# A change to a kernel

A Trainium2 kernel in raw Bass. Each change is traced through the code before it is run; then its result is given, and at the end why.

## The inputs

From the reference program:

~~~python
D_MODEL = 1024
BATCH = 1
SEQ = 2048
DEPTH = 2
MIX_WIDTH = D_MODEL
POOL_WINDOWS = (2, 4, 8, 16)
POOL_WIDTH = MIX_WIDTH // 2
POOL_GROUP = POOL_WIDTH // len(POOL_WINDOWS)
HGRN_WIDTH = MIX_WIDTH - POOL_WIDTH
HGRN_EXPAND = 128
HGRN_HEADS = HGRN_WIDTH // HGRN_EXPAND
HGRN_HEAD_I = HGRN_WIDTH // HGRN_HEADS
HGRN_FDIM = HGRN_HEADS * HGRN_EXPAND
HGRN_CHUNK = 64
EVEN_IN = POOL_WIDTH + 2 * HGRN_FDIM + HGRN_WIDTH + MIX_WIDTH
RWKV_HEAD = 64
RWKV_HEADS = MIX_WIDTH // RWKV_HEAD
DECAY_LORA = 64
ICL_LORA = 64
VALUE_LORA = 32
N_EVEN = (DEPTH + 1) // 2
N_ODD = DEPTH // 2
NORM_EPS = 1e-6
LNX_EPS = 64e-5
F32 = jnp.float32
kernel_name = "hybrid_pool_hgrn2_rwkv7_adaln"
_drawn_inputs = setup_inputs
def setup_inputs(seed: int = 0) -> dict:
    key = jax.random.key(seed)
    ks = iter(jax.random.split(key, 32))
    def nrm(shape, scale):
        return scale * jax.random.normal(next(ks), shape, F32)
    D, W = D_MODEL, MIX_WIDTH
    return {
        "x": nrm((BATCH, SEQ, D), 1.0),
        "c": nrm((BATCH, D), 1.0),
        "ada_w": nrm((DEPTH, D, 3 * D), D ** -0.5),
        "ada_b": nrm((DEPTH, 3 * D), 0.01),
        "pre_g": 1.0 + nrm((DEPTH, D), 0.05),
        "post_g": 1.0 + nrm((DEPTH, D), 0.05),
        "ev_w_in": nrm((N_EVEN, D, EVEN_IN), D ** -0.5),
        "ev_w_out": nrm((N_EVEN, W, D), W ** -0.5),
        "pool_w": nrm((N_EVEN, len(POOL_WINDOWS), POOL_GROUP, POOL_GROUP), POOL_GROUP ** -0.5),
        "pool_scale": 1.0 + nrm((N_EVEN, POOL_WIDTH), 0.1),
        "hgrn_lb_logits": nrm((N_EVEN, HGRN_FDIM), 0.5),
        "hgrn_onorm_g": 1.0 + nrm((N_EVEN, HGRN_WIDTH), 0.05),
        "rw_mu": jax.random.uniform(next(ks), (N_ODD, 6, D), F32),
        "rw_w_rkvz": nrm((N_ODD, 4, D, W), D ** -0.5),
        "rw_w0": jax.random.uniform(next(ks), (N_ODD, W), F32, -5.0, 0.0),
        "rw_w1": nrm((N_ODD, D, DECAY_LORA), D ** -0.5),
        "rw_w2": nrm((N_ODD, DECAY_LORA, W), 0.1 * DECAY_LORA ** -0.5),
        "rw_a0": nrm((N_ODD, W), 0.1),
        "rw_a1": nrm((N_ODD, D, ICL_LORA), D ** -0.5),
        "rw_a2": nrm((N_ODD, ICL_LORA, W), 0.1 * ICL_LORA ** -0.5),
        "rw_k_k": 0.85 + nrm((N_ODD, W), 0.05),
        "rw_k_a": 1.0 + nrm((N_ODD, W), 0.05),
        "rw_r_k": nrm((N_ODD, RWKV_HEADS, RWKV_HEAD), 0.1),
        "rw_lnx_g": 1.0 + nrm((N_ODD, W), 0.05),
        "rw_lnx_b": nrm((N_ODD, W), 0.01),
        "rw_w_out": nrm((N_ODD, W, D), W ** -0.5),
        "rw_v0": nrm((N_ODD - 1, W), 0.1),
        "rw_v1": nrm((N_ODD - 1, D, VALUE_LORA), D ** -0.5),
        "rw_v2": nrm((N_ODD - 1, VALUE_LORA, W), 0.1 * VALUE_LORA ** -0.5),
    }
def setup_inputs(seed=0):
    import zlib
    import numpy as np
    out = dict(_drawn_inputs(seed))
    spreads = {}
    factors = {'ada_b': 2.941,
     'rw_w1': 7.691,
     'rw_w2': 8.0,
     'rw_a0': 2.972,
     'rw_lnx_g': 3.032,
     'rw_lnx_b': 8.0}
    for name, (base, spread) in spreads.items():
        noise = np.random.default_rng([zlib.crc32(name.encode()), seed]).standard_normal(out[name].shape)
        drawn = base * np.exp(spread * noise) if base else spread * noise
        out[name] = jnp.asarray(drawn.astype(out[name].dtype))
    for name, factor in factors.items():
        out[name] = (out[name] * factor).astype(out[name].dtype)
    return out
~~~

## The kernel

This version passes the check below. Parts that the changes do not touch are left out, as marked.

~~~python
from contextlib import ExitStack
import concourse.bass as bass
import concourse.mybir as mybir
from concourse.alu_op_type import AluOpType as ALU
ACT = mybir.ActivationFunctionType
F32 = mybir.dt.float32
I32 = mybir.dt.int32
U8 = mybir.dt.uint8
ds = bass.ds
P = 128
D = 1024
KC = D // P
SEQ = 2048
TB = 512
JT = TB // P
HG = 4
RP = 8
NP = 6
HC = 128
LEVELS = 7
# ... lines 21 to 36 stand in the diff
BANKM = [("lo", 0), ("rk", 0)] + [x for v in range(SEQ // TB * RP)
                                  for x in [("bk", v)] + ([("rk", v + 1)] if v + 1 < SEQ // TB * RP else [])
                                  + ([("lo", (v + 3) // RP)] if (v + 3) % RP == 0 and v + 3 < SEQ // TB * RP else [])] \
    + [("var", SEQ // TB * RP - 1)]
def turn(order, what, v):
    return order.index((what, v))
# ... lines 43 to 59 left out
NU = NB * RP
LORA_SLOT = 0
OUT1_ORDER = [2, 0, 1, 3, 4, 5, 6, 7]
def slot_uses():
    uses = [[x for b in range(NB) for x in ([("hg", b, g) for g in range(HG)] if s < NP else []) + [("o0", b)]]
            for s in range(SLOTS)]
    for v in range(NU):
        b, p = v // RP, v % RP
        if p == 0:
            uses[0].append(("lo", b))
        for i, m in enumerate("krvz"):
            uses[i].append((m, v))
        for i, last in ((0, 2), (1, 2), (2, 1), (3, 1)):
            if b and p == last:
                uses[i].append(("o", b - 1))
    for i in range(4):
        uses[i].append(("o", NB - 1))
# ... lines 77 to 89 left out
    def wait(self, n=None):
# ... lines 91 to 96 left out
def build(nc, io, n_blocks=SEQ // TB):
    ctx = ExitStack()
    with ctx:
        def sb(name, shape, dt=F32):
            return ctx.enter_context(nc.sbuf_tensor(name, shape, dt))
        bank = [ctx.enter_context(nc.psum_tensor(f"bank{i}", [P, 512], F32)) for i in range(8)]
        MS, XB, UZ, YB = bank[4], bank[5], bank[6], bank[7]
        OB = bank[5]
        LV = [bank[6], bank[7]]
        IV = [bank[2], bank[3]]
# ... lines 107 to 120 left out
        ident64 = sb("ident64", [P, 64])
        cent64 = sb("cent64", [P, 64])
        umask = sb("umask", [P, 32], U8)
        r_Q = sb("r_Q", [P, 2, NCH * 64])
        ident = sb("ident", [P, 128])
# ... lines 126 to 142 left out
        h_uf, h_uq, h_vT, h_ugp, h_ugh = ([hview(TB) for _ in range(2)] for _ in range(5))
        h_U = [hview(16 + TB) for _ in range(2)]
        h_sq, h_sgp, h_e1, h_en, h_l2, h_k, h_cum = (hview(TB) for _ in range(7))
        h_D = [hview(TB) for _ in range(2)]
        h_Z = [hview(TB) for _ in range(2)]
        h_sc, h_ec, h_kd, h_kdT, h_pp, h_sqo, h_rn = (hview(TB) for _ in range(7))
# ... lines 149 to 175 left out
        r_AR = [rview(1024) for _ in range(2)]
        r_BK, r_BKt = rview(1024), rview(1024)
        r_Gs = [rview(2048) for _ in range(2)]
        r_VT = rview(TB)
        r_U, r_xs, r_pm = rview(64), rview(64), rview(64)
        xy_at = rpos[0]
        r_X = rview(TB)
        r_Y = [rview(TB) for _ in range(2)]
        r_bv = [rview(TB) for _ in range(2)]
        r_y, r_yd = rview(TB), rview(TB)
        r_z = [rview(TB) for _ in range(2)]
        r_sw, r_cs, r_av, r_k, r_v, r_r, r_ta, r_tb, r_km = (rview(TB) for _ in range(9))
        r_zs = r_pv = r_tb
        r_kn = r_k
        r_ec = [rview(NCH) for _ in range(2)]
# ... lines 191 to 203 left out
        m_ge = wring[:, 4, 512:640]
        m_le = wring[:, 4, 640:768]
        names = """su_rows su_post su_iota su_tr su_param su_csig su_cond su_lbe su_acc su_accd su_mm
        su_done passed own_dve own_act own_pool r_load h1 h1_save n_std n_xn n_tr n_ev_act n_ev_dve w2_in pw_in
        pw_free hp_ready hp_ev h_sig h_gate h_sp h_en h_enc h_l2 h_lsu h_k h_cum h_ec h_dif h_e h_z h_lv h_lvc h_dk h_ek
# ... lines 209 to 215 stand in the diff
        x_pre = [ctx.enter_context(nc.semaphore(f"x_pre{j}")) for j in range(JT)]
        x_out = [ctx.enter_context(nc.semaphore(f"x_out{j}")) for j in range(JT)]
        r_save = [ctx.enter_context(nc.semaphore(f"r_save{j}")) for j in range(JT)]
        w_in = [ctx.enter_context(nc.semaphore(f"w_in{s}")) for s in range(SLOTS)]
        w_used = [ctx.enter_context(nc.semaphore(f"w_used{s}")) for s in range(SLOTS)]
# ... lines 221 to 238 left out
        def gs_at(c, h):
            return ((2 * (c // 4) + h) * 4 + c % 4) * P
        def first(t, m):
            return t.rearrange("p (a x m) -> p a x m", x=2, m=m)[:, :, 0, :]
        def second(t, m):
            return t.rearrange("p (a x m) -> p a x m", x=2, m=m)[:, :, 1, :]
        def packed(t, m):
            return t.rearrange("p (a m) -> p a m", m=m)
        def half_of(h):
            return slice(64 * h, 64 * h + 64)
        @block.sync
        def _(sp):
            n_rows = 0
            for src, at, dst in (
# ... lines 253 to 263 left out
                sp.dma_start(dst[at:at + src.shape[0], :], src).then_inc(S["su_rows"], 16)
                n_rows += 1
            assert n_rows == 14
            for i in range(2 * KC):
# ... lines 268 to 270 left out
                if i % KC == 0:
                    if i:
                        sp.wait_ge(S["su_accd"], 1)
                    sp.dma_start(postb[i // KC], io["post_g"][i // KC:i // KC + 1, :].to_broadcast([P, D])).then_inc(S["su_post"], 16)
                    sp.dma_start(gpost[i // KC], io["ada_b"][i // KC:i // KC + 1, 2 * D:3 * D].to_broadcast([P, D])).then_inc(S["su_post"], 16)
# ... lines 276 to 388 left out
        def _(pe):
            pe.wait_ge(S["su_iota"], 6)
            pe.wait_ge(S["su_rows"], 14 * 16)
            pe.transpose(MS[:, 0:N_A], rowsA[0:N_A, :], ident[0:N_A, 0:N_A]).then_inc(S["su_tr"], 1)
            pe.transpose(XB[:, 0:N_B], rowsB[0:N_B, :], ident[0:N_B, 0:N_B]).then_inc(S["su_tr"], 1)
# ... lines 394 to 434 left out
            def hgrn_mix(b, g):
# ... lines 436 to 451 left out
                for n in range(LEVELS + 1):
# ... lines 453 to 456 left out
                    for c in range(JT):
                        cc = slice(c * HC, (c + 1) * HC)
# ... lines 459 to 465 left out
                pe.matmul(MS[:, :], poolw[:, :], h_pp, start=True, stop=True).then_inc(S["h_po"], 1)
# ... lines 467 to 469 left out
                for c in range(JT):
                    cc = slice(c * HC, (c + 1) * HC)
# ... lines 472 to 477 left out
                for c in range(JT):
                    cc = slice(c * HC, (c + 1) * HC)
# ... lines 480 to 486 left out
                    pe.matmul(MS[:, 0:HC], h_kdT[:, cc], h_vT[q][:, cc], start=True, stop=True).then_inc(S["h_sz"], 1)
# ... lines 488 to 490 left out
                pe.matmul(MS[:, :], ones[:, :], h_sqo, start=True, stop=True).then_inc(S["h_ss"], 1)
# ... lines 492 to 499 left out
            def out_proj(b, l, early=True):
                if l == 0:
                    pe.wait_ge(S["h_y"], 1 + (b + 1) * HG)
                else:
                    pe.wait_ge(S["r_done"], 1 + (b + 1) * RP)
# ... lines 505 to 523 left out
            def lora_down(B):
# ... lines 525 to 527 left out
                pe.wait_ge(S["ms_free"], turn(BANKM, "lo", B))
                w = wring[:, LORA_SLOT, :].rearrange("p (k e) -> p k e", k=KC)
                for k in range(KC):
                    pe.matmul(MS[0:64, :], w[:, k, 0:64], xmv[2][:, k, :], start=(k == 0), stop=(k == KC - 1))
                    mm = pe.matmul(MS[64:128, :], w[:, k, 64:128], xmv[3][:, k, :], start=(k == 0), stop=(k == KC - 1))
                mm.then_inc(S["ms_ready"], 1)
            def project(v, m, n0, n1):
                w = wring[:, m, :].rearrange("p (k e) -> p k e", k=KC)
                for k in range(n0, n1):
                    if k == 0:
                        if m == PROJ_Z:
                            pe.wait_ge(S["b1_free"], turn(BANK1, "z", v))
                        else:
                            pe.wait_ge(S["b0_free"], turn(BANK0, "krv"[m], v))
                        pe.wait_ge(w_in[m], (use(m, "krvz"[m], v) + 1) * 16)
                    if v % RP == 0:
                        pe.wait_ge(S["mx"], mix_at(v // RP, MIX_K + m) + k + 1)
                    mm = pe.matmul(bank[1 if m == PROJ_Z else 0][:, :], w[:, k, :], xmv[MIX_OF[m]][:, k, :],
                                   start=(k == 0), stop=(k == KC - 1))
                if n1 == KC:
                    mm.then_inc(S["b1_ready"] if m == PROJ_Z else S["b0_ready"], 1)
            def lora_up(v, i):
# ... lines 550 to 552 left out
                pe.wait_ge(S["b1_free"], turn(BANK1, "wa"[i], v))
                r = half_of(i)
                pe.matmul(bank[1][:, :], w2a2[r, v % 2, :], lora[r, :], start=True, stop=True).then_inc(S["b1_ready"], 1)
            def key_sum(v):
                pe.wait_ge(S["r_ksq"], v + 1)
                pe.wait_ge(S["b1_free"], turn(BANK1, "ks", v))
                pe.matmul(bank[1][:, :], blk[:, :], r_ta, start=True, stop=True).then_inc(S["b1_ready"], 1)
            def bonus_sum(v):
                pe.wait_ge(S["r_rk"], v + 1)
                pe.wait_ge(S["ms_free"], turn(BANKM, "rk", v))
                pe.matmul(MS[:, :], blk[:, :], r_ta, start=True, stop=True).then_inc(S["ms_ready"], 1)
            def variance(v):
                pe.wait_ge(S["y_sb"], v + 1)
                if v == NU - 1:
                    pe.wait_ge(S["ms_free"], turn(BANKM, "var", v))
                    pe.matmul(MS[:, :], blk[:, :], r_yd, start=True, stop=True).then_inc(S["ms_ready"], 1)
                else:
                    pe.wait_ge(S["b1_free"], turn(BANK1, "var", v))
                    pe.matmul(bank[1][:, :], blk[:, :], r_yd, start=True, stop=True).then_inc(S["b1_ready"], 1)
            def turn_values(v):
                pe.wait_ge(S["b0_free"], turn(BANK0, "v", v) + 1)
                for c in range(NCH):
                    for h in range(2):
                        r = half_of(h)
# ... lines 577 to 592 stand in the diff
                pe.wait_ge(S["bkt"], v)
                pe.wait_ge(S["ixy"], v * 2 * LV_INV)
                for c in range(NCH):
                    for h in range(2):
                        r = half_of(h)
                        mm = pe.matmul(SCORES[2 * (c // 4) + h][:, c % 4 * P:(c % 4 + 1) * P], r_BK[r, c * P:(c + 1) * P],
                                       r_AR[v % 2][r, c * P:(c + 1) * P], start=True, stop=True)
                        if c % 4 == 3:
# ... lines 601 to 640 stand in the diff
                    else:
                        e = 4 * len(EARLY_K[1])
                        out_early(n_blocks - 1, 1, e * (3 * c + gap) // (3 * NCH), e * (3 * c + gap + 1) // (3 * NCH))
# ... lines 644 to 650 stand in the diff
                    pe.wait_ge(S["bkt"], v + 1)
                    pe.wait_ge(S["ms_free"], turn(BANKM, "bk", v) + 1)
                    pe.wait_ge(S["y_sb"], v)
                    if v + 1 < NU:
                        pe.wait_ge(S["sc_free"], (v + 1) * 4 + 2)
# ... lines 656 to 672 stand in the diff
                mm.then_inc(S["ch_yv"], 1)
# ... lines 674 to 680 stand in the diff
                    mm = pe.matmul(YB[r, cc], r_U[s, :], G[s, g + 64:g + P], start=False, stop=True)
                mm.then_inc(S["y_ready"], 1)
                if c + 1 < NCH:
                    keys_values(c + 1)
                ahead(2)
            def quarter(v, x):
                if v < 0:
                    invert(0, INV_CUT[6 * x], INV_CUT[6 * x + 6])
# ... lines 689 to 691 left out
            def period(v):
                inv, pre = v + 1 < NU, v + 2 < NU
                if v < 0:
                    project(0, PROJ_V, 0, KC)
                    bonus_sum(0)
# ... lines 697 to 705 stand in the diff
                        pe.wait_ge(S["ms_free"], turn(BANKM, "bk", v) + 1)
                        pe.wait_ge(S["v_tok"], v + 1)
                        pe.wait_ge(S["bkt"], v + 1)
                        pe.wait_ge(S["y_sb"], v)
# ... lines 710 to 720 stand in the diff
                        variance(v - 1)
                    if inv:
                        bonus_sum(v + 1)
                        project(v + 1, PROJ_V, 5, 6)
                        scores(v + 1)
                        project(v + 1, PROJ_V, 6, KC)
                if not inv:
                    pe.wait_ge(S["b0_free"], turn(BANK0, "v", v) + 1)
                    pe.wait_ge(S["b1_free"], turn(BANK1, "var", v - 1) + 1)
                quarter(v, 0)
                if pre:
                    lora_up(v + 2, 0)
                    project(v + 2, PROJ_K, 0, KC)
                    lora_up(v + 2, 1)
                quarter(v, 1)
                if pre:
                    key_sum(v + 2)
                    project(v + 2, PROJ_R, 0, KC)
                quarter(v, 2)
                if inv:
                    project(v + 1, PROJ_Z, 0, KC)
                else:
                    pe.wait_ge(S["r_done"], 1 + v)
# ... lines 744 to 760 left out
            project(0, PROJ_K, 0, KC)
            lora_up(0, 1)
            key_sum(0)
            project(0, PROJ_R, 0, KC)
# ... lines 765 to 769 left out
        def _(act):
            own = Own(act, S["own_act"])
            act.wait_ge(S["su_tr"], 2)
            act.copy(PA[:, :], MS[:, 0:N_A]).then_inc(S["su_param"], 1)
            act.copy(PB[:, :], XB[:, 0:N_B]).then_inc(S["su_param"], 1)
# ... lines 775 to 803 left out
            def hgrn_evac(b, g, i):
# ... lines 805 to 810 left out
                act.copy(dst, bank[(NP * q + i) % 4][:, :]).then_inc(S["hp_ev"], 1)
# ... lines 812 to 842 left out
            def hgrn_act(b, g):
# ... lines 844 to 864 left out
                act.copy(h_kdT, MS[:, :]).then_inc(S["h_kdT"], 1)
# ... lines 866 to 874 left out
            def out_squares(b, l, gi):
                n0 = (l * n_blocks + b) * 8
                for j in GROUPS[gi]:
                    for n in (2 * j, 2 * j + 1):
                        act.wait_ge(S["op_ready"], n0 + n + 1)
# ... lines 880 to 897 left out
            def lora_act(B):
                act.wait_ge(S["ms_ready"], turn(BANKM, "lo", B) + 1)
                act.nop().then_inc(w_used[LORA_SLOT], 1)
                act.activation(lora[0:64, :], MS[0:64, :], ACT.Tanh).then_inc(S["lo_r"], 1)
                own(act.copy(lora[64:128, :], MS[64:128, :]))
                own.wait()
                act.nop().then_inc(S["lo_r"], 1)
                act.nop().then_inc(S["ms_free"], 1)
            def mix(B, kind, k0=0, k1=KC):
                for k in range(k0, k1):
                    if k == 0:
# ... lines 909 to 911 left out
                        if kind in (MIX_K, MIX_R):
                            act.wait_ge(S["ms_ready"], turn(BANKM, "lo", B) + 1)
                        elif B:
                            m = {MIX_W: "k", MIX_A: "r", MIX_V: "v", MIX_Z: "z"}[kind]
                            if m == "z":
                                act.wait_ge(S["b1_ready"], turn(BANK1, m, B * RP - 1) + 1)
                            else:
                                act.wait_ge(S["b0_ready"], turn(BANK0, m, B * RP - 1) + 1)
                    c = MIX_MU[kind] * KC + k
                    act.mul(xmv[MIX_TO[kind]][:, k, :], h_in[:, k, 1:1 + TB], omu[:, c:c + 1]).then_inc(S["mx_a"], 1)
            def project_evac(v, m):
                if m == PROJ_Z:
                    act.wait_ge(S["b1_ready"], turn(BANK1, "z", v) + 1)
                    act.nop().then_inc(w_used[m], 1)
                    act.wait_ge(S["r_done"], v)
                    act.copy(r_z[v % 2], bank[1][:, :]).then_inc(S["b1_free"], 1)
                    return
                act.wait_ge(S["b0_ready"], turn(BANK0, "krv"[m], v) + 1)
                act.nop().then_inc(w_used[m], 1)
                act.wait_ge(S["v_tr" if m == PROJ_V else "r_arbk"], v)
                act.copy((r_k, r_r, r_v)[m], bank[0][:, :]).then_inc(S["b0_free"], 1)
            def key_squares(v):
                act.wait_ge(S["b0_free"], turn(BANK0, "k", v) + 1)
                if v:
                    act.wait_ge(S["ms_ready"], turn(BANKM, "rk", v - 1) + 1)
                act.activation(r_ta, r_k, ACT.Square, scale=PB[:, v % RP + ROWS_B["k_k"]:v % RP + ROWS_B["k_k"] + 1]).then_inc(S["r_ksq"], 1)
            def lora_evac(v, i):
                act.wait_ge(S["b1_ready"], turn(BANK1, "wa"[i], v) + 1)
# ... lines 940 to 944 left out
            def gate(v):
                act.wait_ge(S["b1_free"], turn(BANK1, "z", v) + 1)
                act.wait_ge(S["r_arbk"], min(v + 2, NU))
                act.activation(r_zs, r_z[v % 2], ACT.Sigmoid).then_inc(S["r_sig"], 1)
            def y_copy(v):
                act.wait_ge(S["y_ready"], (v + 1) * NCH)
                act.wait_ge(S["r_done"], 1 + v)
                act.copy(r_y, YB[:, :])
                act.activation(r_yd, YB[:, :], ACT.Square).then_inc(S["y_sb"], 1)
            def turned(v):
                act.wait_ge(S["v_tr"], v + 1)
                act.copy(r_VT, XB[:, :]).then_inc(S["v_tok"], 1)
                act.wait_ge(S["ms_ready"], turn(BANKM, "bk", v) + 1)
                act.copy(r_BKt[:, 0:512], MS[:, :]).then_inc(S["ms_free"], 1)
# ... lines 959 to 970 stand in the diff
                        act.copy(xy[:, :, 256 * g:256 * g + 256].rearrange("p z (a x m) -> p z a x m", x=2, m=m)[:, :, :, 0, :],
                                 IV[g][:, 128:384].rearrange("p (z a m) -> p z a m", z=2, m=m)).then_inc(S["ixy"], 1)
                    else:
                        act.copy(second(r_Y[v % 2][:, 256 * g:256 * g + 256], m), packed(IV[g][:, 256:384], m))\
                            .then_inc(S["ixy"], 1)
            def quarter_act(v, x):
                if v < 0:
                    inverse_copies(0, INV_CUT[6 * x], INV_CUT[6 * x + 6])
                    return
                for c in range(2 * x, 2 * x + 2):
                    if c == 0:
                        act.wait_ge(S["r_arbk"], v + 1)
                    act.wait_ge(S["ch_m"], v * NCH + c)
                    act.mul(r_pm, Mall[:, v % RP, :], r_ec[v % 2][:, c:c + 1]).then_inc(S["ch_pm"], 1)
                    if v + 1 < NU:
                        inverse_copies(v + 1, INV_CUT[3 * c], INV_CUT[3 * c + 3])
            def period_act(v):
                inv, pre = v + 1 < NU, v + 2 < NU
                B = (v + 3) // RP
                first, second_ = v + 3 == B * RP and B < n_blocks, v + 2 == B * RP and 0 < B < n_blocks
# ... lines 991 to 1002 left out
                if v >= 1:
                    act.wait_ge(S["b1_ready"], turn(BANK1, "var", v - 1) + 1)
                    act.copy(r_yd, bank[1][:, :]).then_inc(S["b1_free"], 1)
                if inv:
                    project_evac(v + 1, PROJ_V)
# ... lines 1008 to 1022 left out
                if v >= 1:
                    act.wait_ge(S["b1_free"], turn(BANK1, "var", v - 1) + 1)
                    own(act.activation(r_yd, r_yd, ACT.Ln, bias=eps_lnx, scale=1.0 / RC))
# ... lines 1026 to 1028 left out
                if first:
# ... lines 1030 to 1036 left out
                if v >= 1:
                    act.activation(r_yd, r_yd, ACT.Exp, scale=-0.5).then_inc(S["r_var"], 1)
                if first:
                    mix(B, MIX_A)
                quarter_act(v, 3)
                if inv:
                    project_evac(v + 1, PROJ_Z)
                if first:
# ... lines 1045 to 1099 left out
            act.wait_ge(S["ms_ready"], turn(BANKM, "var", NU - 1) + 1)
            own(act.activation(r_yd, MS[:, :], ACT.Ln, bias=eps_lnx, scale=1.0 / RC))
            own.wait()
            act.nop().then_inc(S["ms_free"], 1)
            act.activation(r_yd, r_yd, ACT.Exp, scale=-0.5).then_inc(S["r_var"], 1)
# ... lines 1105 to 1109 left out
        def _(dve):
            own = Own(dve, S["own_dve"])
            V = dve
            def step(ins):
# ... lines 1114 to 1127 left out
            V.tensor_scalar(ident[:, :], m_x, 0.0, None, ALU.is_equal).then_inc(S["su_iota"], 3)
# ... lines 1129 to 1201 left out
            for sem in [S["hp_ev"], S["h_y"], S["h_pooled"], S["pw_free"], S["r_done"], S["w2_free"]] + w_used:
# ... lines 1203 to 1234 left out
            def hgrn_decays(b, g):
# ... lines 1236 to 1240 left out
                V.wait_ge(S["h_rst"], 1)
# ... lines 1242 to 1249 left out
            def hgrn(b, g):
# ... lines 1251 to 1258 left out
                def scores(n):
# ... lines 1260 to 1262 left out
                    if n == 0:
                        V.tensor_tensor(sc, lv, ident[:, None, :].to_broadcast([P, JT, HC]), ALU.mult).then_inc(S["h_lvc"], 1)
# ... lines 1265 to 1292 left out
                V.tensor_tensor(dv, cv, cv[:, :, HC - 1:HC].to_broadcast([P, JT, HC]), ALU.subtract).then_inc(S["h_dk"], 1)
# ... lines 1294 to 1311 left out
                for c in range(JT):
                    V.wait_ge(S["h_sz"], U * JT + c + 1)
                    V.wait_ge(S["h_s"], U * (JT + 1) + c + 1)
                    V.scalar_tensor_tensor(out=Scur[:, :], in0=Scur[:, :], scalar=h_ec[:, c * HC + HC - 1:c * HC + HC],
                                           in1=MS[:, 0:HC], op0=ALU.mult, op1=ALU.add).then_inc(S["h_s"], 1)
# ... lines 1317 to 1322 left out
            def residual(b, l, gi):
# ... lines 1324 to 1326 left out
                for j in range(j0, j1):
# ... lines 1328 to 1331 left out
                    for h in range(2):
# ... lines 1333 to 1336 left out
                        step(V.scalar_tensor_tensor(out=t, in0=bank[n][:, :], scalar=stat[:, 1, 8 + j:9 + j], in1=gpost[l][:, hh],
# ... lines 1338 to 1352 left out
            def cv(t):
                return t.rearrange("p (c t) -> p c t", t=RC)
            def rwkv_scan(v):
                V.wait_ge(S["b1_free"], turn(BANK1, "w", v) + 1)
                step(V.tensor_tensor_scan(r_cs, reset64[:, :], r_sw, 0.0, ALU.mult, ALU.add))
                V.tensor_tensor(r_sw, r_cs, r_sw, ALU.subtract).then_inc(S["r_scan"], 1)
            def rwkv_key(v):
                V.wait_ge(S["b1_free"], turn(BANK1, "a", v) + 1)
                V.wait_ge(S["b0_free"], turn(BANK0, "k", v) + 1)
                step(V.tensor_scalar(r_km, r_av, par("k_a", v), omka[:, v % RP:v % RP + 1], ALU.mult, ALU.add))
                own(V.tensor_tensor(r_km, r_km, r_k, ALU.mult))
                V.wait_ge(S["b1_ready"], turn(BANK1, "ks", v) + 1)
# ... lines 1365 to 1368 left out
            def rwkv_rates(v):
                V.wait_ge(S["r_rs"], v + 1)
                step(V.scalar_tensor_tensor(out=r_kn, in0=r_k, scalar=par("k_k", v), in1=r_tb, op0=ALU.mult, op1=ALU.mult))
                V.nop().then_inc(S["k_used"], 1)
                own(V.tensor_tensor(r_av, r_kn, r_av, ALU.mult))
                V.wait_ge(S["b0_free"], turn(BANK0, "r", v) + 1)
                V.scalar_tensor_tensor(out=r_ta, in0=r_r, scalar=par("r_k", v), in1=r_km, op0=ALU.mult, op1=ALU.mult)\
                    .then_inc(S["r_rk"], 1)
            def rwkv_operands(v):
                V.wait_ge(S["r_dec"], v + 1)
                if v:
                    V.wait_ge(S["ms_ready"], turn(BANKM, "bk", v - 1) + 1)
                    V.wait_ge(S["bk_tr"], v)
                ar, bk = (t.rearrange("p (c x t) -> p c x t", x=2, t=RC) for t in (r_AR[v % 2], r_BK))
                own.wait()
                own(V.tensor_copy(r_ec[v % 2][:, :, None], cv(r_cs)[:, :, RC - 1:RC]))
                own(V.scalar_tensor_tensor(out=ar[:, :, 0, :], in0=cv(r_kn), scalar=-1.0, in1=cv(r_sw), op0=ALU.mult, op1=ALU.mult))
                own(V.tensor_tensor(ar[:, :, 1, :], cv(r_r), cv(r_cs), ALU.mult))
                for h in range(2):
                    r = half_of(h)
                    own(V.tensor_tensor(bk[r, :, h, :], cv(r_km)[r], cv(r_pv)[r], ALU.mult))
                    own(V.tensor_tensor(bk[r, :, 1 - h, :], cv(r_av)[r], cv(r_pv)[r], ALU.mult))
                own.wait()
                V.nop().then_inc(S["r_arbk"], 1)
            def rwkv_masks(v):
                G, Y = r_Gs[v % 2], r_Y[v % 2]
                if v > 1:
                    V.wait_ge(S["y_ready"], (v - 1) * NCH)
                for i in range(4):
                    V.wait_ge(S["sc_ready"], v * 4 + i + 1)
                    V.tensor_tensor(G[:, i * 512:(i + 1) * 512].rearrange("p (n e) -> p n e", e=P),
                                    SCORES[i][:, :].rearrange("p (n e) -> p n e", e=P),
                                    gmask[:, None, :].to_broadcast([P, 4, P]), ALU.mult).then_inc(S["sc_free"], 1)
                V.wait_ge(S["x_set"], v + 1)
# ... lines 1403 to 1434 stand in the diff
                    V.tensor_copy(r_xs, XB[:, 0:64]).then_inc(S["ch_xs"], 1)
                    ahead(c, 0)
                    V.wait_ge(S["ch_u"], v * NCH + c + 1)
                    V.tensor_copy(r_U, XB[:, 64:128]).then_inc(S["ch_us"], 1)
                    ahead(c, 1)
                    V.wait_ge(S["ch_z"], v * NCH + c + 1)
                    V.wait_ge(S["ch_pm"], v * NCH + c + 1)
                    V.scalar_tensor_tensor(out=M, in0=UZ[:, 0:64], scalar=r_ec[v % 2][:, c:c + 1],
                                           in1=r_pm, op0=ALU.mult, op1=ALU.add).then_inc(S["ch_m"], 1)
                    ahead(c, 2)
            def rwkv_gate(v):
                V.wait_ge(S["r_sig"], v + 1)
                own(V.tensor_tensor(r_z[v % 2], r_z[v % 2], r_zs, ALU.mult))
            def rwkv_finish(v):
                V.wait_ge(S["r_var"], v + 1)
                step(V.scalar_tensor_tensor(out=r_y, in0=r_y, scalar=par("lnx_g", v), in1=r_yd, op0=ALU.mult, op1=ALU.mult))
                step(V.scalar_tensor_tensor(out=r_y, in0=r_y, scalar=par("lnx_b", v), in1=r_bv[v % 2], op0=ALU.add, op1=ALU.add))
                V.tensor_tensor(yTv[:, v % RP, :], r_y, r_z[v % 2], ALU.mult).then_inc(S["r_done"], 1)
            def rwkv_bonus(v):
                V.wait_ge(S["ms_ready"], turn(BANKM, "rk", v) + 1)
                V.wait_ge(S["b0_free"], turn(BANK0, "v", v) + 1)
                V.tensor_tensor(r_bv[v % 2], MS[:, :], r_v, ALU.mult).then_inc(S["ms_free"], 1)
            def rwkv_period(v):
                inv, pre = v + 1 < NU, v + 2 < NU
                B = (v + 3) // RP
                first, second_ = v + 3 == B * RP and B < n_blocks, v + 2 == B * RP and 0 < B < n_blocks
                third = v + 1 == (v + 1) // RP * RP and 0 < v + 1 < NU
                if inv:
# ... lines 1463 to 1470 left out
                if inv:
# ... lines 1472 to 1482 left out
                if first:
# ... lines 1484 to 1491 left out
                if inv:
                    rwkv_bonus(v + 1)
                if first:
# ... lines 1495 to 1541 left out
        def _(gp):
            own = Own(gp, S["own_pool"])
            gp.iota(i_s, [[0, 128]], base=0, channel_multiplier=1).then_inc(S["su_iota"], 1)
            gp.iota(i_t, [[1, 128]], base=0, channel_multiplier=0).then_inc(S["su_iota"], 1)
            gp.iota(i_r, [[1, TB]], base=0, channel_multiplier=0).then_inc(S["su_iota"], 1)
            def windows(b, gg, q):
# ... lines 1548 to 1550 left out
                gp.wait_ge(S["h_pooled"], 1 + U)
                gp.wait_ge(S["hp_ev"], 1 + U * NP + PROJ_U + 1)
                own(gp.tensor_copy(uu[:, 0:16], halo[:, g:g + 1, :]))
                own.wait()
                own(gp.tensor_copy(halo[:, g:g + 1, :], uu[:, TB:TB + 16]))
                src = uu
                for w in range(HG):
                    o = 1 << w
                    lo = 2 * o - 1
                    ins = gp.tensor_tensor(ws[:, w, lo:528], src[:, lo:528], src[:, lo - o:528 - o], ALU.add)
# ... lines 1561 to 1563 left out
                gp.nop().then_inc(S["h_win"], 1)
                own.restart()
            own(gp.memset(reset128, 1.0))
            own.wait()
            gp.memset(reset128.rearrange("p (c t) -> p c t", t=HC)[:, :, 0:1], 0.0).then_inc(S["h_rst"], 1)
            for b in range(n_blocks):
                if b:
                    gp.wait_ge(S["h_y"], 1 + b * HG)
                for j in range(JT):
                    gp.dma_start(xm[:, XP + j * D:XP + (j + 1) * D], x_v[b:b + 1][0][:, j, :]).then_inc(x_pre[j], 16)
                for gg in range(HG // 2):
                    for q in range(2):
                        windows(b, gg, q)
            gp.wait_ge(S["h1_save"], n_blocks * 16)
# ... lines 1578 to 1584 stand in the diff
                for t in (r_X, r_Y[v % 2]):
                    own(gp.tensor_copy(t.rearrange("p (c e) -> p c e", e=64), ident64[:, None, :].to_broadcast([P, NCH, 64])))
# ... lines 1587 to 1593 stand in the diff
_INS = ["x", "c", "ada_w", "ada_b", "pre_g", "post_g", "ev_w_in", "ev_w_out", "pool_w", "pool_scale", "hgrn_lb_logits",
        "hgrn_onorm_g", "rw_mu", "rw_w_rkvz", "rw_w0", "rw_w1", "rw_w2", "rw_a0", "rw_a1", "rw_a2", "rw_k_k", "rw_k_a",
        "rw_r_k", "rw_lnx_g", "rw_lnx_b", "rw_w_out"]
def kernel(**inputs):
    import numpy as _np
# ... lines 1599 to 1611 left out
~~~

## The check

Each version is built for the chip and then run in the instruction-level simulator with its race detector on. The run must end, and the outputs must be finite and agree with the reference within bounds. A version can fail by a data race, a semaphore race, a deadlock, NaN or inf, wrong values, a read of memory that it has not written, or a refusal by the build. The simulator fills memory that was never written with NaN and refuses most reads of bytes that still belong to an earlier tile. The race detector takes semaphore waits and drains, with what follows from them, as order. Queue order serves between TensorE's matmuls and transposes, except in the row-tile case below; on another engine it does not order a compute instruction's write after an earlier compute instruction's read, whatever the distance. It also counts as data races, when nothing orders them, two engines on one PSUM bank and 32-partition quadrant, reads included; two matmuls from different row tiles of one tiling mode into one bank and quadrant; and two Pool instructions in which different Q7 cores both read or both write the same 16 partitions, the cores being counted from each operand's start partition. A wait on an engine's compute instruction covers its earlier compute instructions. Most reads of SBUF or PSUM bytes last written under another tensor's name are refused, padding included.

## Change 1, to the kernel above

~~~diff
--- before.py
+++ after.py
@@ -21,16 +21,27 @@
 RC = 64
 NCH = TB // RC
 LV_INV = 5
-INV_PARTS = 6 * LV_INV
+INV_PARTS = 4 * LV_INV
 ARENA = 19760
 GROUPS = [(0, 1), (2,), (3,)]
 EARLY_K = [[0, 1, 2, 4, 5, 6], [0, 1, 2, 3, 4, 5, 6]]
 PROJ_K, PROJ_R, PROJ_V, PROJ_Z = range(4)
-QUARTER_INV = [[2, 1, 2, 1, 2, 0], [2, 1, 2, 1, 2, 0], [2, 1, 1, 1, 2, 0], [2, 1, 1, 1, 2, 0]]
+QUARTER_INV = [[1, 0, 1, 0, 2, 1], [1, 0, 2, 1, 0, 1], [2, 1, 0, 1, 0, 2], [1, 0, 1, 0, 1, 1]]
 INV_CUT = [0]
 for _n in sum(QUARTER_INV, []):
     INV_CUT.append(INV_CUT[-1] + _n)
 assert INV_CUT[-1] == INV_PARTS
+def inverse_part(n):
+    if n == 0:
+        return 0, 0
+    k, i = 1 + (n - 1) // 4, (n - 1) % 4
+    return k, i + (k == LV_INV and i == 2)
+COPY_CUT = [[] for _ in range(3 * NCH)]
+for _x in range(3 * NCH):
+    for _n in range(INV_CUT[_x], INV_CUT[_x + 1]):
+        if inverse_part(_n)[1] == 0:
+            COPY_CUT[_x].append((inverse_part(_n)[0], 0))
+            COPY_CUT[_x if _x % 6 == 5 else _x + 1].append((inverse_part(_n)[0], 1))
 BANK0 = [(m, v) for v in range(SEQ // TB * RP) for m in "krv"]
 BANK1 = [x for v in range(SEQ // TB * RP) for x in ([("var", v - 3)] if v >= 3 else []) + [("w", v), ("a", v), ("ks", v)]
          + ([("z", v - 1)] if v else [])] + [(m, SEQ // TB * RP - i) for m, i in (("var", 3), ("z", 1), ("var", 2))]
@@ -209,7 +220,7 @@
         h_kd h_kt h_kdT h_qd h_win h_pp h_po h_pooled h_s h_sz h_o h_osq h_ss h_rn h_y op_ready op_std ob
         mx_a mx lo_in lo_r b0_ready b0_free b1_ready b1_free ms_ready ms_free w2_free
         r_ksq r_tbm r_rs r_scan r_dec k_used r_rk r_arbk v_tr v_tok bk_tr bkt sc_ready sc_free
-        h_rst x_set q_set y0 iq_ready iq ixy_ready ixy ch_x ch_xs ch_yv ch_u ch_us ch_z ch_m ch_pm y_ready y_sb r_sig r_var r_done""".split()
+        h_rst x_set q_set y0 y0_ready iq_ready iqo_ready iq ixy_ready ixo_ready ixy ch_x ch_xs ch_yv ch_u ch_us ch_z ch_m ch_pm y_ready y_sb r_sig r_var r_done""".split()
         S = {n: ctx.enter_context(nc.semaphore(n)) for n in names}
         su_ada = [ctx.enter_context(nc.semaphore(f"su_ada{i}")) for i in range(4)]
         x_in = [ctx.enter_context(nc.semaphore(f"x_in{j}")) for j in range(JT)]
@@ -577,16 +588,17 @@
                         mm = pe.matmul(XB[r, c * RC:(c + 1) * RC], r_v[r, c * RC:(c + 1) * RC], cent64[r, :],
                                        start=True, stop=True)
                 mm.then_inc(S["v_tr"], 1)
-            def turn_keys(v, x):
+            def turn_keys(v):
                 pe.wait_ge(S["r_arbk"], v + 1)
-                if x:
-                    pe.wait_ge(S["ch_m"], v * NCH)
-                else:
-                    pe.wait_ge(S["ms_free"], turn(BANKM, "bk", v))
-                for c in range(4):
-                    mm = pe.transpose((UZ if x else MS)[:, c * P:(c + 1) * P], r_BK[:, (4 * x + c) * P:(4 * x + c + 1) * P],
-                                      ident[:, :])
-                mm.then_inc(S["bk_tr"] if x else S["ms_ready"], 1)
+                pe.wait_ge(S["ms_free"], turn(BANKM, "bk", v))
+                pe.wait_ge(S["ch_m"], v * NCH)
+                for c in range(NCH):
+                    for h, x in ((0, 0), (1, 1), (0, 1), (1, 0)):
+                        r = half_of(h)
+                        mm = pe.matmul((UZ if h else MS)[half_of(x), c * RC:(c + 1) * RC],
+                                       r_BK[r, c * P + 64 * x:c * P + 64 * x + 64], ident64[r, :], start=True, stop=True)
+                        if c == NCH - 1 and h != x:
+                            mm.then_inc(S["bk_tr"] if h else S["ms_ready"], 1)
             def scores(v):
                 pe.wait_ge(S["r_arbk"], v + 1)
                 pe.wait_ge(S["v_tok"], v)
@@ -601,40 +613,81 @@
                             mm.then_inc(S["sc_ready"], 1)
             def invert(v, n0, n1):
                 G, Y = r_Gs[v % 2], r_Y[v % 2]
+                def tile(c, h):
+                    return half_of(1 - h), half_of(h if c >= 4 else 1 - h), slice(c * 64, c * 64 + 64), c % 4 * 32
+                def start_of(c, h, k):
+                    p, q, cc, at = tile(c, h)
+                    return pe.matmul(packed(IV[c // 4][q if k else p, at:at + 32], 1 << k), G[p, gs_at(c, h):gs_at(c, h) + 64],
+                                     first(X[p, cc] if k else ident64[p, :], 1 << k), start=True, stop=True)
+                def columns(c, h, k):
+                    p, q, cc, at = tile(c, h)
+                    return pe.matmul(packed(IV[c // 4][p, 128 + at:160 + at], 1 << k), Y[q, cc], first(r_Q[q, k % 2, cc], 1 << k),
+                                     start=True, stop=True)
+                def transposes(c, h, k):
+                    p, q, cc, at = tile(c, h)
+                    return pe.matmul(packed(IV[c // 4][q, 256 + at:288 + at], 1 << k), r_Q[q, k % 2, cc], second(Y[q, cc], 1 << k),
+                                     start=True, stop=True)
+                X = r_X
                 for n in range(n0, n1):
-                    k, i = (0, n) if n < 2 else (1 + (n - 2) // 6, (n - 2) % 6)
-                    g = i if i < 2 else i % 2 if k == LV_INV else (i - 2) // 2
-                    m = 1 << k
-                    each = [(c, h, half_of(1 - h), slice(c * 64, c * 64 + 64), (c - 4 * g) * 32)
-                            for c in range(4 * g, 4 * g + 4) for h in range(2)]
-                    if i < 2:
+                    k, step = inverse_part(n)
+                    if step == 0:
                         if k == 0:
                             pe.wait_ge(S["sc_free"], v * 4 + 4)
                         elif k == 1:
-                            pe.wait_ge(S["iq"], v * 12 + g + 1)
+                            pe.wait_ge(S["iq"], v * 12 + 2)
                         else:
-                            pe.wait_ge(S["ixy"], v * 10 + 2 * (k - 2) + g + 1)
-                        for c, h, r, cc, at in each:
-                            mm = pe.matmul(packed(IV[g][r, at:at + 32], m), G[r, gs_at(c, h):gs_at(c, h) + 64],
-                                           first(r_X[r, cc] if k else ident64[r, :], m), start=True, stop=True)
-                        mm.then_inc(S["iq_ready"], 1)
-                        continue
-                    pe.wait_ge(S["iq"], v * 12 + 2 * k + g + 1)
-                    if i % 2 == 0 and k < LV_INV:
+                            pe.wait_ge(S["ixy"], v * 10 + 2 * (k - 2) + 2)
+                        for c in range(4):
+                            for h in range(2):
+                                mm = start_of(c, h, k)
+                                if c == 3:
+                                    mm.then_inc(S["iq_ready"], 1)
+                            for h in range(2):
+                                mm = start_of(c + 4, h, k)
+                                if c == 3:
+                                    mm.then_inc(S["iqo_ready"], 1)
+                            if k == 1:
+                                for h in range(2):
+                                    p, q, cc, at = tile(c + 4, h)
+                                    mm = pe.matmul(IV[1][q, 256 + at:288 + at], ident64[p, :],
+                                                   second(G[p, gs_at(c + 4, h):gs_at(c + 4, h) + 64], 1), start=True, stop=True)
+                                    if c == 3:
+                                        mm.then_inc(S["y0_ready"], 1)
+                    elif step == 1:
+                        pe.wait_ge(S["iq"], v * 12 + 2 * k + 1)
                         if k == 1:
-                            pe.wait_ge(S["y0"], v + 1)
-                        for c, h, r, cc, at in each:
-                            pe.matmul(packed(IV[g][r, 128 + at:160 + at], m), Y[r, cc], first(r_Q[r, k % 2, cc], m),
-                                      start=True, stop=True)
+                            pe.wait_ge(S["y0"], 2 * v + 1)
+                        for c in range(4):
+                            for h in range(2):
+                                mm = transposes(c, h, k)
+                                if k == LV_INV and c == 3:
+                                    mm.then_inc(S["ixy_ready"], 1)
+                    elif step == 2:
+                        pe.wait_ge(S["iq"], v * 12 + 2 * k + 2)
+                        if k == 1:
+                            pe.wait_ge(S["y0"], 2 * v + 2)
+                        for c in range(4):
+                            for h in range(2):
+                                mm = columns(c, h, k)
+                                if c == 3:
+                                    mm.then_inc(S["ixy_ready"], 1)
+                            for h in range(2):
+                                mm = columns(c + 4, h, k)
+                                if c == 3:
+                                    mm.then_inc(S["ixo_ready"], 1)
                     else:
-                        for c, h, r, cc, at in each:
-                            mm = pe.matmul(packed(IV[g][r, 256 + at:288 + at], m), r_Q[r, k % 2, cc], second(Y[r, cc], m),
-                                           start=True, stop=True)
-                        mm.then_inc(S["ixy_ready"], 1)
+                        pe.wait_ge(S["iq"], v * 12 + 2 * k + 2)
+                        for c in range(4, 8):
+                            for h in range(2):
+                                mm = transposes(c, h, k)
+                                if c == 7:
+                                    mm.then_inc(S["ixy_ready"], 1)
             def chunk(v, c):
                 G, AR, Y, M = r_Gs[v % 2], r_AR[v % 2], r_Y[v % 2], Mall[:, v % RP, :]
                 heads = [(h, half_of(h), half_of(1 - h), gs_at(c, h)) for h in range(2)]
                 cc = slice(c * RC, (c + 1) * RC)
+                def at(c, h):
+                    return half_of(h if c >= 4 else 1 - h)
                 def ahead(gap):
                     if v + 1 < NU:
                         invert(v + 1, INV_CUT[3 * c + gap], INV_CUT[3 * c + gap + 1])
@@ -644,7 +697,7 @@
                 def keys_values(c):
                     for h in range(2):
                         r, g = half_of(h), gs_at(c, h)
-                        pe.matmul(XB[half_of(1 - h), 0:64], G[r, g:g + 64], r_VT[r, c * RC:(c + 1) * RC], start=True, stop=False)
+                        pe.matmul(XB[at(c, h), 0:64], G[r, g:g + 64], r_VT[r, c * RC:(c + 1) * RC], start=True, stop=False)
                 if c == 0:
                     pe.wait_ge(S["ixy"], (v + 1) * 2 * LV_INV)
                     pe.wait_ge(S["v_tok"], v + 1)
@@ -656,17 +709,17 @@
                     keys_values(0)
                 pe.wait_ge(S["ch_m"], v * NCH + c)
                 for h, r, s, g in heads:
-                    mm = pe.matmul(XB[s, 0:64], AR[r, c * P:c * P + 64], M[r, :], start=False, stop=True)
+                    mm = pe.matmul(XB[at(c, h), 0:64], AR[r, c * P:c * P + 64], M[r, :], start=False, stop=True)
                 mm.then_inc(S["ch_x"], 1)
                 pe.wait_ge(S["y_ready"], v * NCH + c)
                 for h, r, s, g in heads:
                     pe.matmul(YB[r, cc], M[r, :], AR[r, c * P + 64:(c + 1) * P], start=True, stop=False)
                 for h, r, s, g in heads:
-                    pe.matmul(UZ[r, 0:64], r_BKt[r, c * P + 64 * h:c * P + 64 * h + 64], r_VT[r, cc], start=True, stop=False)
+                    pe.matmul(UZ[r, 0:64], r_BKt[r, 512 * h + c * RC:512 * h + (c + 1) * RC], r_VT[r, cc], start=True, stop=False)
                 ahead(0)
                 pe.wait_ge(S["ch_xs"], v * NCH + c + 1)
                 for h, r, s, g in heads:
-                    mm = pe.matmul(XB[s, 64:128], Y[s, cc], r_xs[s, :], start=True, stop=True)
+                    mm = pe.matmul(XB[s, 64:128], Y[at(c, h), cc], r_xs[at(c, h), :], start=True, stop=True)
                 mm.then_inc(S["ch_u"], 1)
                 for h, r, s, g in heads:
                     mm = pe.matmul(YB[r, cc], r_VT[r, cc], G[r, g + 64:g + P], start=False, stop=False)
@@ -674,7 +727,7 @@
                 ahead(1)
                 pe.wait_ge(S["ch_us"], v * NCH + c + 1)
                 for h, r, s, g in heads:
-                    mm = pe.matmul(UZ[r, 0:64], r_BKt[s, c * P + 64 * h:c * P + 64 * h + 64], r_U[s, :], start=False, stop=True)
+                    mm = pe.matmul(UZ[r, 0:64], r_BKt[s, 512 * h + c * RC:512 * h + (c + 1) * RC], r_U[s, :], start=False, stop=True)
                 mm.then_inc(S["ch_z"], 1)
                 pe.wait_ge(S["ch_yv"], v * NCH + c + 1)
                 for h, r, s, g in heads:
@@ -697,9 +750,8 @@
                     scores(0)
                 else:
                     turn_values(v)
-                    turn_keys(v, 0)
+                    turn_keys(v)
                     if v > RP and v % RP == 1:
-                        turn_keys(v, 1)
                         pe.wait_ge(S["b0_free"], turn(BANK0, "v", v + 1))
                         pe.wait_ge(S["b1_free"], turn(BANK1, "var", v - 1))
                         pe.wait_ge(S["ixy"], (v + 1) * 2 * LV_INV)
@@ -710,11 +762,7 @@
                         out_proj(v // RP - 1, 1, early=False)
                         pe.wait_ge(S["ob"], 8 * n_blocks + 8 * (v // RP - 1) + 2)
                     if inv:
-                        project(v + 1, PROJ_V, 0, 3)
-                    if not (v > RP and v % RP == 1):
-                        turn_keys(v, 1)
-                    if inv:
-                        project(v + 1, PROJ_V, 3, 5)
+                        project(v + 1, PROJ_V, 0, 5)
                     if v > RP and v % RP == 1:
                         pe.wait_ge(S["ob"], 8 * n_blocks + 8 * (v // RP))
                     if v:
@@ -959,12 +1007,14 @@
                 act.wait_ge(S["bk_tr"], v + 1)
                 act.copy(r_BKt[:, 512:1024], UZ[:, :]).then_inc(S["bkt"], 1)
             def inverse_copies(v, n0, n1):
-                for n in range(max(n0, 2), n1):
-                    k, i = 1 + (n - 2) // 6, (n - 2) % 6
-                    if k < LV_INV and i not in (3, 5) or k == LV_INV and i < 2:
+                for n in range(n0, n1):
+                    k, step = inverse_part(n)
+                    if step < 2 and not (step == 1 and k == LV_INV):
                         continue
-                    g, m = (i - 2) // 2 if k < LV_INV else i % 2, 1 << k
-                    act.wait_ge(S["ixy_ready"], v * 2 * LV_INV + 2 * (k - 1) + g + 1)
+                    g, m = step // 3, 1 << k
+                    act.wait_ge(S["ixy_ready"], 4 * (v * LV_INV + k - 1) + 2 * g + 2)
+                    if g:
+                        act.wait_ge(S["ixo_ready"], 2 * (v * (LV_INV - 1) + min(k, LV_INV - 1)))
                     if k < LV_INV:
                         t = TB * (1 + v % 2) + m
                         xy = arena[:, xy_at:xy_at + 2 * t].rearrange("p (z t) -> p z t", z=2)
@@ -1403,32 +1453,33 @@
                 V.wait_ge(S["sc_free"], v * 4 + 4)
                 for h in range(2):
                     s = half_of(1 - h)
-                    y = Y[s, :].rearrange("p (a c x z) -> p a c x z", a=2, c=4, z=2)[:, :, :, :, 1]
-                    n = G[s, :].rearrange("p (a h c x z) -> p a h c x z", a=2, h=2, c=4, z=2)[:, :, h, :, 0:32, 1]
-                    for a in range(2):
-                        own(V.copy_predicated(y[:, a], umask[s, None, :].to_broadcast([64, 4, 32]), n[:, a]))
+                    y = Y[s, 0:256].rearrange("p (c x z) -> p c x z", c=4, z=2)[:, :, :, 1]
+                    n = G[s, :].rearrange("p (a h c x z) -> p a h c x z", a=2, h=2, c=4, z=2)[:, 0, h, :, 0:32, 1]
+                    own(V.copy_predicated(y, umask[s, None, :].to_broadcast([64, 4, 32]), n))
                 own.wait()
                 V.nop().then_inc(S["y0"], 1)
-            def rwkv_inverse(v, n0, n1):
-                for n in range(n0, n1):
-                    k, g = (0, n) if n < 2 else (1 + (n - 2) // 6, (n - 2) % 6)
-                    if g > 1:
-                        continue
+            def rwkv_inverse(v, copies):
+                for k, g in copies:
                     m = 1 << k
                     dst = r_Q[:, k % 2, :] if k else r_X
-                    V.wait_ge(S["iq_ready"], v * 12 + 2 * k + g + 1)
+                    V.wait_ge(S["iqo_ready"] if g else S["iq_ready"], 2 * (v * (LV_INV + 1) + k + 1))
                     if k:
                         V.wait_ge(S["q_set"], v * LV_INV + max(k - 2, 0))
                     V.copy_predicated(first(dst[:, 256 * g:256 * g + 256], m).rearrange("p (c a) m -> p c a m", c=4),
                                       first(smask[:, k, :], m)[:, None].to_broadcast([P, 4, 32 // m, m]),
                                       packed(IV[g][:, 0:128], m).rearrange("p (c a) m -> p c a m", c=4)).then_inc(S["iq"], 1)
+                    if k == 1 and g:
+                        V.wait_ge(S["y0_ready"], 2 * (v + 1))
+                        V.copy_predicated(second(r_Y[v % 2][:, 256:512], 1).rearrange("p (c a) m -> p c (a m)", c=4),
+                                          umask[:, None, :].to_broadcast([P, 4, 32]),
+                                          IV[1][:, 256:384].rearrange("p (c x) -> p c x", c=4)).then_inc(S["y0"], 1)
             def rwkv_quarter(v, x):
                 if v < 0:
-                    rwkv_inverse(0, INV_CUT[6 * x], INV_CUT[6 * x + 6])
+                    rwkv_inverse(0, sum(COPY_CUT[6 * x:6 * x + 6], []))
                     return
                 def ahead(c, gap):
                     if v + 1 < NU:
-                        rwkv_inverse(v + 1, INV_CUT[3 * c + gap], INV_CUT[3 * c + gap + 1])
+                        rwkv_inverse(v + 1, COPY_CUT[3 * c + gap])
                 M = Mall[:, v % RP, :]
                 for c in range(2 * x, 2 * x + 2):
                     V.wait_ge(S["ch_x"], v * NCH + c + 1)
@@ -1578,7 +1629,8 @@
             for j in range(JT):
                 gp.wait_ge(r_save[j], n_blocks * 16)
             for v in range(NU):
-                gp.wait_ge(S["iq_ready"], v * 12)
+                gp.wait_ge(S["iq_ready"], 2 * v * (LV_INV + 1))
+                gp.wait_ge(S["iqo_ready"], 2 * v * (LV_INV + 1))
                 gp.wait_ge(S["ixy"], v * 2 * LV_INV)
                 if v > 1:
                     gp.wait_ge(S["y_ready"], (v - 1) * NCH)
@@ -1587,7 +1639,8 @@
                 own.wait()
                 gp.nop().then_inc(S["x_set"], 1)
                 for k in range(1, LV_INV + 1):
-                    gp.wait_ge(S["ixy_ready"], v * 2 * LV_INV + 2 * k)
+                    gp.wait_ge(S["ixy_ready"], 4 * (v * LV_INV + k))
+                    gp.wait_ge(S["ixo_ready"], 2 * (v * (LV_INV - 1) + min(k, LV_INV - 1)))
                     gp.tensor_copy(r_Q[:, k % 2, :].rearrange("p (c e) -> p c e", e=64),
                                    ident64[:, None, :].to_broadcast([P, NCH, 64])).then_inc(S["q_set"], 1)
             own.restart()
~~~

### Trace

1. Hunks in order.
- Constants: INV_PARTS 30→20, new QUARTER_INV, `inverse_part`, `COPY_CUT`.
- New semaphores y0_ready, iqo_ready, ixo_ready.
- `turn_keys`: 32 matmuls of 64×64 into MS (h=0) and UZ (h=1) replace the transposes; incs ms_ready, bk_tr.
- `invert`: four steps; IV[0]=bank2, IV[1]=bank3; c≥4 outputs change partition half; new y0 matmul.
- `chunk`: `at(c,h)` on XB and Y; new r_BKt columns.
- `period`: one `turn_keys(v)`; `project(...,0,5)`.
- ACT `inverse_copies`: new counts.
- DVE: y0 split in two; copies follow COPY_CUT.
- Pool: new counts.

2. Constants. The QUARTER_INV rows sum to 5+5+6+4=20, so the assert holds. `inverse_part`: n=0→(0,0); n=1..4→k=1, steps 0..3; n=17,18,19→(5,0),(5,1),(5,3). INV_CUT=0,1,1,2,2,4,5,6,6,8,9,9,10,12,13,13,14,14,16,17,17,18,18,19,20. Step-0 parts n=0,1,5,9,13,17 fall in x=0,2,6,11,15,19, so x+1≤20 stays inside COPY_CUT.

3. Counts per v.
- iq_ready and iqo_ready: 2 per k, 12 per v. The DVE wait 2(6v+k+1) and the Pool wait 12v agree.
- ixy_ready: k<5 gives 2 (step 2) + 2 (step 3); k=5 gives 2 (step 1) + 2 (step 3); 20 per v. ACT waits 4(5v+k−1)+2g+2: k=1 gives 2 and 4, k=5 gives 18 and 20.
- ixo_ready: 8 per v; the wait 2(4v+min(k,4)) matches.
- ixy: 2 per k, 10 per v, as `v * 2 * LV_INV` expects.
- y0: 2 per v, waited at 2v+1 and 2v+2. y0_ready: 2 per v.
All counts agree.

4. `turn_keys` banks. h=0 matmuls read partitions 0–63 and write only MS; h=1 read 64–127 and write only UZ. Each bank sees one row tile within the function. For v≥1 UZ last held `chunk` output read by DVE, and `pe.wait_ge(S["ch_m"], v * NCH)` covers it; the ms_free wait covers MS. The last MS write is (0,1) at c=7 and carries ms_ready; the last UZ write (1,0) carries bk_tr. Removed with the `turn_keys(v, 1)` calls are r_arbk and ch_m waits, both kept in the merged function.

5. r_BKt layout. Column 512h+64c, partition half x, holds the transpose of bk[half h, c, x]. `bk[r, :, h, :]` is the key, so half h holds keys of head h and half 1−h holds b. `r_BKt[r, 512*h+...]` meets r_VT[r] and `r_BKt[s, ...]` meets r_U[s]. Operand partitions match.

6. Row tiles in `invert`. Could two row tiles write one bank and quadrant? The Trainium skill, "PSUM — Partial Sum Buffer", states that they must not do so at once. For c<4, p=q, so rows and output partitions coincide. For c≥4 in IV[1]: start_of with k≥1 and the y0 matmul have rows p, output q; columns has rows q, output p; transposes and start_of with k=0 have rows equal to output. Within a step each output half gets one row tile. Between steps on IV[1]:
- k0 start → k1 start: iq≥12v+2, the DVE copy of IV[1], which waited iqo_ready.
- start (rows 1−h into half h) → columns (rows h into half 1−h): the same row-to-half pairing, and iq≥2k+2 precedes it.
- columns(c+4) in step 2 → transposes in step 3: half 0 gets columns(c+4,h=1) from rows 64–127, then transposes(4,h=0) from rows 0–63. Different row tiles, same bank, same quadrants.

7. What orders step 2 before step 3? Step 3 has only `pe.wait_ge(S["iq"], v * 12 + 2 * k + 2)`, already met before step 2, so any order must come from waits in between. Placement: n=3 and n=4 both lie in x=4 (INV_CUT 2→4), i.e. chunk c=1, gap 1, one call `invert(v+1, 2, 4)`. Check against `inverse_part`: n=2→(1,1), n=3→(1,2), n=4→(1,3). x=4 spans [2,4), which is n=2,3; n=4 is x=5. So the first placement was wrong: step 2 is at c=1 gap 1, step 3 at c=1 gap 2.

8. Between gap 1 and gap 2 of a chunk stands `pe.wait_ge(S["ch_us"], ...)`. DVE's ch_us copy waited ch_u, a matmul issued before ahead(1), so it does not cover step 2. Next, `ch_yv` is also incremented before ahead(1). The ch_z and y_ready increments are not waited before `ahead(2)`. For v≥0 nothing printed orders columns(7,h) before transposes(4,h) across row tiles.

9. The prologue is plainer. `quarter(v<0, 0)` calls `invert(0, INV_CUT[0], INV_CUT[6])` = n 0..4 with no chunk between. Step 2 ends with columns(3,0), columns(3,1), columns(7,0), columns(7,1). columns(7,0): rows 0–63, output `IV[1][64:128, 224:256]`. columns(7,1): rows 64–127, output `IV[1][0:64, 224:256]`. Then the wait iq≥4, satisfied earlier. Then transposes(4,0): rows 0–63, output `IV[1][0:64, 256:288]`; transposes(4,1): rows 64–127, output `IV[1][64:128, 256:288]`. Both are 64×64 tiles. Step 3 has no wait on ixo_ready, which columns(7,h) increments; only ACT and Pool wait on it. The check counts this pair as a race, and queue order does not serve across row tiles. The old code kept rows and output on one slice `r`, so the conflict is new.

10. Anything earlier? Step 0, k=1: DVE copy (1,0) waits iq_ready≥4 and reads IV[0] while PE still writes only IV[1]. Copy (1,1) reads IV[1][:, 0:128] after iqo_ready≥4, incremented by start_of(7,h). After those, PE issues the c=3 y0 matmuls into `IV[1][q, 352:384]`, which carry y0_ready. DVE waits y0_ready only after that first copy. In between, copy (1,0) is earlier on DVE and orders nothing later. So a DVE read of bank 3 overlaps a PE write of bank 3 on the same quadrants, at n=1 of v=0. That is two engines on one bank and quadrant, unordered on every schedule, met before the pair of step 9.

11. IV[0] briefly. Step 1 waits iq≥2k+1, the DVE read of IV[0], and then writes it. ACT's g=0 copy follows ixy_ready from columns(3,h), after which PE writes only IV[1]. The next step 0 waits ixy for both copies. Bank 2 is ordered.

12. `chunk`. For c≥4, XB[at] has rows h and output h; then `XB[s, 64:128]` has rows h and output 1−h, behind the ch_xs wait. For c<4 the layout is the old one. keys_values(c+1) follows ch_us, which covers ch_u. Operands Y[at] and r_xs[at] share partitions, and no conflict shows here.

13. The y0 read of `IV[1][:, 256:384]`: all four 32-column pieces and both halves are written at step 0, k=1, before y0_ready reaches 2(v+1); step 2 waits y0≥2v+2. Builder limits on the new copy_predicated are not in the printed lines.

14. Weighing. Counts agree and no wait cycle appeared. Two PSUM conflicts on bank 3 lack any ordering wait. The first is DVE's copy (1,1) against the last y0 matmuls (step 10); the second is columns(7,h) against transposes(4,h) from opposite row tiles (step 9). Both arise in the first inversion, so a data race is expected.

Verdict before the run: it fails with a data race (chance of passing: 5 in 100).

### Result

The version failed with a data race.

~~~text
PsumBankConflict: PSUM bank conflict (core 0): DVE READ(bank3) and the earlier PE WRITE(bank3) both use PSUM bank 3, partitions 0-31, and nothing orders them: the earlier instruction is PE instruction #2601 and engine DVE is only synchronized with PE instructions through #2600.
Prior Instruction I-4477 :  PE Matmult out=[dt.float32@bank3_set+352:[[512, 64], [1, 32]]] in=[dt.float32@arena_set+1270145:[[19760, 64], [2, 32]], dt.float32@ident64_set+4096:[[64, 64], [1, 64]]] start_tensor_calc=True stop_tensor_calc=True tile_size=(64, 64) tile_position=(64, 0)  update:S[y0_ready]++1
Current Instruction I-30831 : DVE CopyPredicated wait:S[q_set]>=0 out=[dt.float32@r_Q_set+768:[[1024, 128], [4, 64], [1, 2]]] in=[dt.uint8@smask_set+64:[[384, 128], [0, 4], [4, 16], [1, 2]], dt.float32@bank3_set:[[512, 128], [1, 128]]]  update:S[iq]++1
~~~

## Trying a fix

Step 10 found it: PE #2601 is the y0 matmul for chunk 7, head 0, at `bank3_set+352`; DVE copy (1,1) is covered only through #2600, `start_of(7, 1, 1)`. The `y0_ready` wait must precede that copy. Step 9's row-tile pair also needs a wait on `ixo_ready`.

~~~diff
--- before.py
+++ after.py
@@ -678,4 +678,5 @@
                     else:
                         pe.wait_ge(S["iq"], v * 12 + 2 * k + 2)
+                        pe.wait_ge(S["ixo_ready"], 2 * (v * (LV_INV - 1) + min(k, LV_INV - 1)))
                         for c in range(4, 8):
                             for h in range(2):
@@ -1466,9 +1467,10 @@
                     if k:
                         V.wait_ge(S["q_set"], v * LV_INV + max(k - 2, 0))
+                    if k == 1 and g:
+                        V.wait_ge(S["y0_ready"], 2 * (v + 1))
                     V.copy_predicated(first(dst[:, 256 * g:256 * g + 256], m).rearrange("p (c a) m -> p c a m", c=4),
                                       first(smask[:, k, :], m)[:, None].to_broadcast([P, 4, 32 // m, m]),
                                       packed(IV[g][:, 0:128], m).rearrange("p (c a) m -> p c a m", c=4)).then_inc(S["iq"], 1)
                     if k == 1 and g:
-                        V.wait_ge(S["y0_ready"], 2 * (v + 1))
                         V.copy_predicated(second(r_Y[v % 2][:, 256:512], 1).rearrange("p (c a) m -> p c (a m)", c=4),
                                           umask[:, None, :].to_broadcast([P, 4, 32]),
~~~

Both y0 matmuls of chunk 7 finish before DVE first reads bank 3, and neither needs that copy, so no cycle arises. The new PE wait counts 8 increments of `ixo_ready` per v, all issued earlier; at k = 5 it is already met. It separates the two row tiles. The main remaining risk is a later race, or wrong values in the chunks with c >= 4, that the stop at the first fault hid. Chance of passing: 77 in 100.

The patched version passed the check.

The run bears out both waits together; neither hunk was tested alone, so step 9's race is unproven by a run, and the patched version was not run on a chip. It cures the fault and gives up the overlap of copy (1, 1) with chunk 7's y0 matmuls and, for k = 1 to 3, that of step 2's last `columns` matmuls with step 3's `transposes`. The forecast's "before DVE first reads bank 3" is false: copy (0, 1) read it at k = 0. At k = 5 the new PE wait orders nothing more.

## Why change 1 failed

In the original kernel `iq_ready` sat on the last matmul into the bank before that copy.

The rule is the check's and the Trainium skill's ("PSUM — Partial Sum Buffer"): two engines must not use one bank and quadrant at once, even at disjoint columns. On a chip an overlap raises `PSUM_COLLISION` and the reader can get wrong data (not run).

The trace in hindsight. Step 10 decided it, naming the reported pair, columns 352:384 and v = 0.

Step 2 is false at "x=0,2,6,11,15,19": n=17 falls in x=20 (INV_CUT[20]=17, INV_CUT[21]=18), so the bound is 21, still inside the 24 entries. Step 7's "n=3 and n=4 both lie in x=4" is false (n=4 is x=5) and was corrected there. Step 11 does not hold as worded at k = 5, which has no `columns`: ACT's g=0 copy there follows `transposes(3,h)`, and the next step 0 (v+1, k = 0) waits `sc_free`, which follows `ixy` through the `ixy` wait before the scores. Its finding that bank 2 is ordered stands.

The result settles step 13's doubt on the new `copy_predicated`: the build accepted it.

The pair of steps 6–9, `columns` against `transposes` from opposite row tiles, was not reported, since the run stopped earlier. In the patched version the `ixo_ready` wait orders it, and the pass agrees with that.

To carry over. When a change adds matmuls into a PSUM bank that another engine reads after a ready semaphore, check that each matmul writing that bank and quadrant is ordered either before the read or after it; disjoint columns, or a second semaphore waited only after the read, do not order them.
